# A change to a kernel

A Trainium2 kernel in Tile. Each change is traced through the code before it is run; then its result is given, and at the end why.

## The inputs

From the reference program:

~~~python
D_MODEL = 1024
BATCH = 1
SEQ = 256
DEPTH = 1
N_MEM = 256
CONV_CH = D_MODEL
CONV_WIDTH = 31
N_HEADS = 8
HEAD_DIM = D_MODEL // N_HEADS
ATTN_W = N_HEADS * HEAD_DIM
IDX_HEADS = 8
IDX_DIM = 64
TOPK_MAX = 256
Q_BLOCK = 128
X_HEADS = 4
X_HEAD_DIM = 128
X_W = X_HEADS * X_HEAD_DIM
D_FF = 4 * D_MODEL
EPS = 1e-6
IN_SIZES = (CONV_CH, CONV_CH, ATTN_W, ATTN_W, ATTN_W, IDX_HEADS * IDX_DIM, IDX_DIM, IDX_HEADS, D_MODEL, D_MODEL)
IN_WIDTH = sum(IN_SIZES)
kernel_name = "hybrid_conformer_dsa_gated_block"
_drawn_inputs = setup_inputs
def setup_inputs(seed: int = 0) -> dict:
    key = jax.random.key(seed)
    ks = jax.random.split(key, 24)
    f32 = jnp.float32
    def w(k, shape, fan_in):
        return jax.random.normal(k, shape, f32) * (fan_in ** -0.5)
    def gain(k, shape):
        return 1.0 + 0.02 * jax.random.normal(k, shape, f32)
    def bias(k, shape):
        return 0.02 * jax.random.normal(k, shape, f32)
    return {
        "x": jax.random.normal(ks[0], (BATCH, SEQ, D_MODEL), f32),
        "mem": jax.random.normal(ks[1], (BATCH, N_MEM, D_MODEL), f32),
        "norm_mix_g": gain(ks[2], (DEPTH, D_MODEL)),
        "w_in": w(ks[3], (DEPTH, D_MODEL, IN_WIDTH), D_MODEL),
        "b_gate": bias(ks[4], (DEPTH, 2 * D_MODEL)),
        "conv_w": w(ks[5], (DEPTH, CONV_WIDTH, CONV_CH), CONV_WIDTH),
        "conv_b": bias(ks[6], (DEPTH, CONV_CH)),
        "conv_ln_g": gain(ks[7], (DEPTH, CONV_CH)),
        "conv_ln_b": bias(ks[8], (DEPTH, CONV_CH)),
        "w_conv_out": w(ks[9], (DEPTH, CONV_CH, D_MODEL), CONV_CH),
        "w_attn_out": w(ks[10], (DEPTH, ATTN_W, D_MODEL), ATTN_W),
        "w_mix_out": w(ks[11], (DEPTH, D_MODEL, D_MODEL), D_MODEL),
        "norm_x_g": gain(ks[12], (DEPTH, D_MODEL)),
        "norm_mem_g": gain(ks[13], (DEPTH, D_MODEL)),
        "wx_q": w(ks[14], (DEPTH, D_MODEL, X_W), D_MODEL),
        "wx_kv": w(ks[15], (DEPTH, D_MODEL, 2 * X_W), D_MODEL),
        "wx_o": w(ks[16], (DEPTH, X_W, D_MODEL), X_W),
        "norm_ffn_g": gain(ks[17], (DEPTH, D_MODEL)),
        "w_ff1": w(ks[18], (DEPTH, D_MODEL, D_FF), D_MODEL),
        "w_ff2": w(ks[19], (DEPTH, D_FF, D_MODEL), D_FF),
        "norm_final_g": gain(ks[20], (D_MODEL,)),
    }
def setup_inputs(seed=0):
    import zlib
    import numpy as np
    out = dict(_drawn_inputs(seed))
    spreads = {}
    factors = {'norm_mix_g': 3.263,
     'b_gate': 8.0,
     'conv_b': 3.866,
     'conv_ln_g': 7.228,
     'conv_ln_b': 8.0,
     'norm_x_g': 8.0,
     'norm_mem_g': 8.0,
     'norm_ffn_g': 9.772,
     'norm_final_g': 8.86}
    for name, (base, spread) in spreads.items():
        noise = np.random.default_rng([zlib.crc32(name.encode()), seed]).standard_normal(out[name].shape)
        drawn = base * np.exp(spread * noise) if base else spread * noise
        out[name] = __import__('jax').numpy.asarray(drawn.astype(out[name].dtype))
    for name, factor in factors.items():
        out[name] = (out[name] * factor).astype(out[name].dtype)
    return out
~~~

## The kernel

This version passes the check below. Parts that the changes do not touch are left out, as marked.

~~~python
from contextlib import ExitStack
import concourse.bass as bass
import concourse.tile as tile
from concourse import mybir
from concourse.masks import make_identity
from concourse._compat import with_exitstack
F32 = mybir.dt.float32
F32R = mybir.dt.float32r
BF16 = mybir.dt.bfloat16
AF = mybir.ActivationFunctionType
ALU = mybir.AluOpType
AX = mybir.AxisListType
PSUM = bass.MemoryType.PSUM
P = 128
D = 1024
S = 256
# ... lines 17 to 22 stand in the diff
K_TOP = 64
IDX_SCALE = float((8 ** -0.5) * (64 ** -0.5))
ATT_SCALE = float(HD ** -0.5)
NEG_FILL = -1.0e38
NEG_TAKEN = -3.4e38
NEG_BIAS = -1.0e30
STREAM = (
    [("xk", i) for i in range(2)]
    + [("conv", i) for i in range(4)]
    + [("qi", i) for i in range(2)]
# ... lines 33 to 37 left out
    + [("ga", i) for i in range(4)]
    + [("ao", i) for i in range(4)]
    + [("co", i) for i in range(4)]
    + [("mix", i) for i in range(4)]
    + [("xq", i) for i in range(2)]
    + [("xv", i) for i in range(2)]
    + [("xo", i) for i in range(2)]
    + [("f1", 0), ("f1", 1)]
    + [(n, i) for i in range(14) for n, i in (("f1", i + 2), ("f2", i))]
# ... lines 47 to 57 stand in the diff
    def __getattr__(self, name):
        fn = getattr(self.engine, name)
        def call(*args, **kwargs):
            out = kwargs["out"] if "out" in kwargs else args[0]
            n = 1
            for d in out.shape[1:]:
                n *= d
            self.total += self.price(n, args, kwargs)
# ... lines 66 to 82 stand in the diff
    highs = ctx.enter_context(tc.tile_pool(name="highs", bufs=HALVES))
    lows = ctx.enter_context(tc.tile_pool(name="lows", bufs=HALVES))
    work = ctx.enter_context(tc.tile_pool(name="work", bufs=2))
    small = ctx.enter_context(tc.tile_pool(name="small", bufs=4))
    psum = ctx.enter_context(tc.tile_pool(name="psum", bufs=2, space=PSUM))
    def t8(name, dt=F32, shape=(P, KT, S)):
        return big.tile(list(shape), dt, tag="t8", bufs=12, name=name)
    def w2(name, dt=F32, shape=(P, 512)):
        return work.tile(list(shape), dt, tag="w2", bufs=8, name=name)
    def bank(tag, bufs, name):
        return psum.tile([P, 512], F32, tag=tag, bufs=bufs, name=name)
    def ps_mm(name):
        return bank("mm", 2, name)
    def ps_acc(name):
# ... lines 97 to 106 stand in the diff
        nload[0] += 1
        key = STREAM[c]
        raw = t8(f"raw{c}", F32, (P, N_CHUNK)) if c in EARLY else raws.tile([P, N_CHUNK], F32, tag="raw", name=f"raw{c}")
        n = KT * NK if key[0] == "ki" else N_CHUNK
# ... lines 111 to 121 stand in the diff
            whole[key] = raw.rearrange("p (k n) -> p k n", k=2 * KT)
            return
        parts = 1 if key[0] == "ki" else 2
        for q in range(parts):
            ns = slice(q * n // parts, (q + 1) * n // parts)
            high_jobs.append(lambda ns=ns, q=q, last=q == parts - 1: high(key, c, raw, ns, q, last))
    def high(key, c, raw, ns, q, last):
        n = ns.stop - ns.start
        hi = highs.tile([P, N_CHUNK // 2], F32R, tag="hi", name=f"hi{c}_{q}")[:, :n]
        lo = lows.tile([P, N_CHUNK // 2], F32R, tag="lo", name=f"lo{c}_{q}")[:, :n]
# ... lines 132 to 145 left out
    nsplit, nused, held = [0], [0], [1]
    def weights(kind, i, half, kt):
        key = (kind, i, half)
        while key not in prepared:
            split_high()
            split_low()
        nused[0] += 1
        return [w.rearrange("p (k n) -> p k n", k=kt) for w in prepared.pop(key)]
    chains, fill, turn, done = [], [], [0], []
    waiting = [False]
    def split_ahead():
        if not waiting[0]:
            split_low()
        split_high()
    def tick():
# ... lines 161 to 169 stand in the diff
        turn[0] = q
        q.pop(0)()
        if not q:
            fill.remove(q)
    def finish(chain):
        while chain in chains:
            tick()
    def start(gen):
        chains.append(gen)
        return gen
    def split(hi, lo, src):
        act(hi, src, AF.Copy)
        dve.tensor_tensor(out=lo, in0=src, in1=hi.bitcast(F32), op=ALU.subtract)
    def mm3(ps, ah, al, bh, bl, start, stop, skip=False):
# ... lines 184 to 231 stand in the diff
    cw = cst.tile([P, KT, TAPS], F32, name="cw")
# ... lines 233 to 242 stand in the diff
    zero = w2("zero")
    nc.vector.memset(zero, 0.0)
    zero_r = cst.tile([P, 512], F32R, name="zero_r")
    nc.vector.tensor_copy(zero_r, zero)
    ident = cst.tile([P, P], F32, name="ident")
    make_identity(nc, ident)
    half = cst.tile([P, 2], F32, name="half")
    nc.gpsimd.memset(half, -0.5)
    onesd = cst.tile([P, P], F32, name="onesd")
    nc.gpsimd.memset(onesd, 1.0 / D)
    table = cst.tile([P, 1], F32, name="table")
    nc.gpsimd.memset(table, 0.0)
    ki2 = cst.tile([P, S], F32, name="ki2")
# ... lines 256 to 262 stand in the diff
        nc.gpsimd.tensor_tensor(out=rs, in0=ms, in1=half, op=ALU.pow)
        return rs
    def row_square(src, rb, ss):
        junk = w2(f"junk_{src.name if hasattr(src, 'name') else ''}{rb}", BF16, (P, D))
        act(junk, src[:, rb, :], AF.Square, accum_out=ss[:, rb : rb + 1])
    def rsqrt(sums, name):
        ps = ps_aux(f"ps_{name}")
        for rb in range(2):
            pe.matmul(ps[:, 2 * rb : 2 * rb + 2], sums[:, rb * P : rb * P + P], onesd[:, :2], start=True, stop=True)
        ms = small.tile([P, 2], F32, tag="ms", name=f"ms_{name}")
        dve.tensor_scalar(ms, ps[:, :4].rearrange("p (r t) -> p r t", r=2)[:, :, 0], EPS, None, ALU.add)
        return power(ms, name)
    def spread(cols, name):
        ps = ps_aux(f"ps_{name}")
        for rb in range(2):
            pe.transpose(ps[:, rb * P : rb * P + P], cols[:, rb : rb + 1].to_broadcast([P, P]), ident)
        return ps[:, :S]
    def scaled_parts(hi, lo, src, gain):
        act(hi, src, AF.Copy, scale=gain)
        dve.scalar_tensor_tensor(out=lo, in0=src, scalar=gain, in1=hi.bitcast(F32), op0=ALU.mult, op1=ALU.subtract)
# ... lines 283 to 289 stand in the diff
        pe.matmul(ps[:, :S], whole[("xk", i)][:, ct * KT + kt, :], mem_t[:, kt, :], start=kt == 0, stop=kt == KT - 1)
# ... lines 291 to 298 stand in the diff
        row_square(x_rm, rb, ss)
    for rb in range(2):
        ms = small.tile([P, 1], F32, tag="ms1", name=f"ms_n{rb}")
        dve.tensor_scalar(ms, ss[:, rb : rb + 1], 1.0 / D, EPS, ALU.mult, ALU.add)
        rs = small.tile([P, 1], F32, tag="rs1", name=f"rs_n{rb}")
        nc.gpsimd.tensor_tensor(out=rs, in0=ms, in1=half[:, 0:1], op=ALU.pow)
        dve.tensor_scalar(x_rm[:, rb, :], x_rm[:, rb, :], rs[:, 0:1], None, ALU.mult)
    for ct in range(2):
        act(kx[:, ct, :], psk[ct][:, :S], AF.Copy)
# ... lines 308 to 310 left out
    for kt in range(KT):
        mem_keys(psk[0], 1, 0, kt)
    for rb in range(2):
        for kt in range(KT):
            pe.transpose(ptn[kt // 2][:, (kt % 2) * S + rb * P : (kt % 2) * S + rb * P + P],
                         x_rm[:, rb, kt * P : kt * P + P], ident)
# ... lines 317 to 325 stand in the diff
        act(kx[:, 2 + ct, :], psk[ct][:, :S], AF.Copy)
    split_high()
    pe.total = dve.total = 0.0
    rs_m = cst.tile([P, 2], F32, name="rs_m")
    mrb = cst.tile([P, S], F32, name="mrb")
    def memory():
        mem_rm = t8("mem_rm", F32, (P, 2, D))
        nc.sync.dma_start(mem_rm, mem.rearrange("(r p) d -> p r d", p=P))
        yield
        yield
        yield
        ss = small.tile([P, 2], F32, tag="ss", name="ss_m")
        for rb in range(2):
            row_square(mem_rm, rb, ss)
            yield
        dve.tensor_scalar(ss, ss, 1.0 / D, EPS, ALU.mult, ALU.add)
        nc.gpsimd.tensor_tensor(out=rs_m, in0=ss, in1=half, op=ALU.pow)
        yield
        act(mrb, spread(rs_m, "mrb"), AF.Copy)
    mem2 = []
    def memory_parts():
        mem_t = t8("mem_t2")
# ... lines 348 to 381 stand in the diff
        sg = w2(f"sg{i}", F32, (P, S))
        act(sg, psg[:, :S], AF.Sigmoid)
        tick()
        psa = conv_tile(i, 1)
# ... lines 386 to 399 stand in the diff
    tile_b(ps, wk, n2)
    for j in range(2):
        act(ki2[j * 64 : j * 64 + 64, :], ps[:64, :S], AF.Copy)
    wi_t = w2("wi_t", F32, (P, S))
    act(wi_t[64:NK, :], ps[64:NK, :S], AF.Copy, scale=IDX_SCALE)
    tick()
    wi = cst.tile([P, 2, 8], F32, name="wi")
    bias = [cst.tile([P, P * (qb + 1)], F32, name=f"bias{qb}") for qb in range(2)]
# ... lines 408 to 423 left out
    def index_scores():
        ps = ps_aux("ps_wi")
        for rb in range(2):
            pe.transpose(ps[:, rb * 8 : rb * 8 + 8], wi_t[64:NK, rb * P : rb * P + P], ident[64:NK, 64:NK])
        dve.tensor_copy(wi, ps[:, :16].rearrange("p (r h) -> p r h", r=2))
        for qb in range(2):
# ... lines 430 to 432 left out
            for g in range(4 // per):
                banks = [ps_acc(f"ps_idx{qb}{g}{j}").rearrange("p (a n) -> p a n", a=per) for j in range(2)]
                for a in range(per):
                    for j in range(2):
                        rows = slice(64 * j, 64 * j + 64)
                        pe.matmul(banks[j][:, a, :], qi_t[rows, per * g + a, qb * P : qb * P + P], ki2[rows, :nk],
                                  start=True, stop=True)
                for j in range(2):
# ... lines 441 to 443 left out
                    for a in range(per):
                        h = 2 * (per * g + a) + j
                        if h == 0:
                            dve.tensor_scalar(score, rl[:, a, :], wi[:, qb, 0:1], None, ALU.mult)
                        else:
                            dve.scalar_tensor_tensor(out=score, in0=rl[:, a, :], scalar=wi[:, qb, h : h + 1], in1=score,
                                                     op0=ALU.mult, op1=ALU.add)
            causal(score, qb, NEG_FILL)
            yield
            fill.insert(0, choose(qb, score))
    start(index_scores())
# ... lines 455 to 462 stand in the diff
            wh, wl = weights(kind, 2 * hf + q // 2, q % 2, 2)
            split_ahead()
            for rb in range(2):
# ... lines 466 to 472 stand in the diff
            if q == 3 and ready is not None:
                ready.append(True)
            tick()
    act(table, table, AF.Exp)
    v_rm = t8("v_rm", F32, (P, 2, D))
    for hf in range(2):
        form_a("v", hf, n2, v_rm, (1.0, 1.0))
# ... lines 480 to 489 stand in the diff
        for c, cs in enumerate(pairs):
            dve.tensor_tensor(out=acc[:, cs, :], in0=acc[:, cs, :], in1=mub, op=ALU.subtract)
            sq = vs if c == 0 else w2(f"sq_vr{c}", F32, (P, 2, S))
            act(sq, acc[:, cs, :], AF.Square)
            if c > 1:
                dve.tensor_tensor(out=vs, in0=vs, in1=before, op=ALU.add)
            before = sq
        waiting[0] = True
        yield
        waiting[0] = False
        dve.tensor_tensor(out=vs, in0=vs, in1=before, op=ALU.add)
        dve.tensor_tensor(out=vs[:, 0, :], in0=vs[:, 0, :], in1=vs[:, 1, :], op=ALU.add)
        yield
        rs = rsqrt(vs[:, 0, :], "vr")
        yield
        while not gates:
            yield
        act(table, table, AF.Silu)
        rsb = spread(rs, "rsb").unsqueeze(1).to_broadcast([P, 2, S])
        for c, cs in enumerate(pairs):
            dve.tensor_tensor(out=acc[:, cs, :], in0=acc[:, cs, :], in1=rsb, op=ALU.mult)
            for t in (2 * c, 2 * c + 1):
                act(acc[:, t, :], acc[:, t, :], AF.Silu, scale=lng[:, t : t + 1], bias=lnb[:, t : t + 1])
        normed.append(True)
        for c in range(4):
# ... lines 515 to 523 stand in the diff
        ps = ps_acc(f"ps_s{h}")
        pe.matmul(ps[:, 0:P], q[:, 0:P], k[:, 0:P], start=True, stop=True)
        pe.matmul(ps[:, P : 3 * P], q[:, P:S], k, start=True, stop=True)
        t = w2(f"att_t{h}", F32, (P, 3 * P))
        mx = small.tile([P, 2], F32, tag="mx", name=f"mx{h}")
        sm = small.tile([P, 2], F32, tag="sm", name=f"sm{h}")
        for qb in range(2):
            dve.tensor_tensor_reduce(out=t[:, parts[qb]], in0=ps[:, parts[qb]], in1=bias[qb], scale=1.0,
                                     scalar=-3.0e38, op0=ALU.add, op1=ALU.max, accum_out=mx[:, qb : qb + 1])
        dve.tensor_scalar(mx, mx, -ATT_SCALE, None, ALU.mult)
# ... lines 534 to 543 left out
        yield
# ... lines 545 to 547 left out
        ptr = w2(f"ptr{h}", F32, (P, 3 * P))
        act(ptr, pt[:, : 3 * P], AF.Copy)
        yield
        po = ps_aux(f"ps_o{h}")
        hs = slice(h * HD, h * HD + HD)
# ... lines 553 to 568 stand in the diff
    gates = []
    def gate_sigmoid():
        while len(headed) < NH:
            yield
        act(table, table, AF.Sigmoid)
        for c in range(4):
            cs = slice(2 * c, 2 * c + 2)
            act(ga_t[:, cs, :], ga_t[:, cs, :], AF.Sigmoid)
            if c == 1:
# ... lines 578 to 616 stand in the diff
            self.late, self.late_parts = late, []
            self.name, self.due, self.sums = name, [], w2(f"sums_{name}", F32, (P, 2, S))
        def pair(self, ct):
            src = h_t[:, ct : ct + 2, :]
            if ct == 0:
                act(self.sums, src, AF.Square)
                return
            sq = w2(f"sq_{self.name}{ct}", F32, (P, 2, S))
            act(sq, src, AF.Square)
# ... lines 626 to 630 left out
        def add(self):
# ... lines 632 to 638 left out
        def by_row(self, ps, parts, exponent=-0.5):
# ... lines 640 to 644 left out
            for rb in range(2):
                dve.tensor_scalar(ms[:, rb : rb + 1], ps[rb][:, 0:1], EPS, None, ALU.add)
            if exponent == -0.5:
                return power(ms, self.name)
            dve.reciprocal(ms, ms)
            return ms
    def residual(x2, g):
        def go(ct, ps):
# ... lines 653 to 663 stand in the diff
            if ct % 2 == 1:
                sq_x.pair(ct - 1)
            else:
                sq_x.add()
        return go
# ... lines 669 to 683 stand in the diff
        yield
        dve.tensor_scalar(sc, rs, ATT_SCALE, None, ALU.mult)
        dve.tensor_scalar(nsc, rs, -ATT_SCALE, None, ALU.mult)
        scale_x.append(True)
    scale_x, valued = [], []
    def cross_head(h):
        yield
        while not scale_x:
            yield
        ps = ps_acc(f"ps_xs{h}").rearrange("p (r n) -> p r n", r=2)
        for rb in range(2):
# ... lines 695 to 700 left out
        for rb in range(2):
# ... lines 702 to 705 left out
        for rb in range(2):
# ... lines 707 to 709 left out
        for rb in range(2):
            for kb in range(2):
                pe.transpose(pt[:, kb, rb * P : rb * P + P], p[:, rb, kb * P : kb * P + P], ident)
        ptr = w2(f"xptr{h}", F32, (P, 2, S))
        act(ptr, pt, AF.Copy)
        yield
        while not valued:
            yield
# ... lines 718 to 733 stand in the diff
        banks = [ps_acc(f"ps_{name}{c}") for c in range(4)]
        banks_of.update({ct: banks[ct // 2].rearrange("p (j n) -> p j n", j=2) for ct in range(KT)})
        return [banks[ct // 2][:, (ct % 2) * S : (ct % 2) * S + S] for ct in range(KT)]
    def form_c(kind, i, dst, x2, ks):
        for k in range(2):
            w = weights(kind, i, k, 1)
            split_ahead()
            if kind == "xo":
# ... lines 742 to 748 stand in the diff
        w = [weights(kind, i, k, 1) for k in range(2)]
        held[0] = 2
        for ct in range(0, KT, 2):
# ... lines 752 to 764 stand in the diff
    lows_of = []
    sq_f = Squares("ff")
    def xo_residual(ct):
# ... lines 768 to 780 stand in the diff
    h_rm = t8("h_rm", F32, (P, 2, D))
    g_out = t8("g_out", F32, (P, D))
    nc.sync.dma_start(g_out, gout.partition_broadcast(P))
    r2 = []
    def ff_scale():
        for ct in range(0, KT, 2):
            sq_f.pair(ct)
            yield
            sq_f.add()
        sq_f.fold(True)
        yield
        yield
        r2.append(sq_f.by_row([ps_aux(f"ps_ff{rb}")[:, :2] for rb in range(2)], [sq_f.sums[:, 0, :]], -1))
        for rb in range(2):
            for hf in range(2):
                yield
                ps = ps_aux(f"ps_hr{rb}{hf}")
                for j in range(4):
                    pe.transpose(ps[:, j * P : j * P + P], h_t[:, 4 * hf + j, rb * P : rb * P + P], ident)
                act(h_rm[:, rb, hf * 512 : hf * 512 + 512], ps, AF.Copy)
# ... lines 801 to 809 stand in the diff
    def ff1(c):
        parts = t8(f"fs{c}", F32R, (P, 4, S))
        jobs = []
        def after(ct, ps):
            jobs.append(start(activation(ps, ct, parts[:, ct % 2, :], parts[:, 2 + ct % 2, :])))
        if c == 0:
            form_b_late("f1", c, f2, after, ps_of=ps_aux)
        else:
            form_b("f1", c, f2, after)
        return parts[:, :2, :], parts[:, 2:, :], jobs
# ... lines 820 to 827 stand in the diff
    rs = small.tile([P, 2], F32, tag="rso", name="rs_o")
    def last_residual(rb, n, lo, hi):
        h = h_rm[:, rb, lo:hi]
        dve.scalar_tensor_tensor(out=h, in0=dst[rb][lo // 512][:, lo % 512 : lo % 512 + hi - lo],
                                 scalar=r2[0][:, rb : rb + 1], in1=h, op0=ALU.mult, op1=ALU.add)
        junk = w2(f"junk_o{rb}{n}")
        act(junk[:, : hi - lo], h, AF.Square, scale=1.0 / 32, accum_out=ss[:, rb, n : n + 1])
# ... lines 835 to 841 left out
    def last_norm(rb):
# ... lines 843 to 845 left out
        scale = rs[:, rb : rb + 1]
        for n, (lo, hi) in enumerate(((0, 352), (352, 704), (704, D))):
            cols = hg[:, rb, lo:hi]
# ... lines 849 to 868 left out
    ws = {(c, k): weights("f2", c, k, 1) for c in (14, 15) for k in range(2)}
    for rb in range(2):
        for n, lo, hi in ((0, 0, 512), (2, 512, D)) if rb == 0 else ((0, 0, 512), (1, 512, 768), (2, 768, D)):
# ... lines 872 to 875 left out
def _stream(np, w):
    w_in = w["w_in"]
    a, g, q, k, v, qi = (w_in[:, o : o + n] for o, n in
                         ((0, D), (D, D), (2 * D, D), (3 * D, D), (4 * D, D), (5 * D, 512)))
    gc, ga = w_in[:, 5704 : 5704 + D], w_in[:, 6728 : 6728 + D]
    def cols(m, i):
        return m[:, i * 256 : i * 256 + 256].reshape(KT, P, 2, P).transpose(2, 0, 1, 3).reshape(2 * KT, P, P)
    def quarter(m, i, nkt):
        hf, kq = divmod(i, nkt // 4)
        return m[kq * 512 : kq * 512 + 512, hf * 512 : hf * 512 + 512].reshape(4, P, 512)
    out = np.empty((len(INDEX), P, KT * S), np.float32)
    for (kind, i), n in INDEX.items():
# ... lines 888 to 905 left out
def kernel(**inputs):
# ... lines 907 to 912 left out
    def cols(v):
# ... lines 914 to 923 left out
    args = [nc.dram_tensor(f"in_{n}_dram", a.shape, mybir.dt.from_np(a.dtype), kind="ExternalInput").ap()
            for n, a in arrays.items()]
    args.append(nc.dram_tensor("out_0_dram", (2, P, D), F32, kind="ExternalOutput").ap())
# ... lines 927 to 931 left out
~~~

## The check

Each version is built for the chip and then run in the instruction-level simulator with its race detector on. The run must end, and the outputs must be finite and agree with the reference within bounds. A version can fail by a data race, a semaphore race, a deadlock, NaN or inf, wrong values, a read of memory that it has not written, or a refusal by the build. The simulator fills memory that was never written with NaN and refuses most reads of bytes that still belong to an earlier tile. Tile gives a tile its slot at its first write; tiles of one tag take their slots in the order in which the code first writes them, while other ready work may be reordered; a deadlock over slots is found when the kernel is built.

## Change 1, to the kernel above

~~~diff
--- before.py
+++ after.py
@@ -17,6 +17,7 @@
 KT = D // P
 EPS = 1e-6
 TAPS = 31
+ADDED = (13, 12)
 NH = 8
 HD = 128
 XH = 4
@@ -47,11 +48,12 @@
     + [("f2", 14), ("f2", 15)]
 )
 INDEX = {c: n for n, c in enumerate(c for c in STREAM if c[0] != "ki")}
+BY_BANK = (0, 2, 4, 6, 1, 3, 5, 7)
 NK = 72
 N_CHUNK = KT * S
 HALVES = 6
-EARLY = (3, STREAM.index(("co", 0)))
-WHOLE = (("xk", 0), ("xk", 1), ("co", 0))
+EARLY = (3,)
+WHOLE = (("xk", 0), ("xk", 1))
 class Counted:
     def __init__(self, engine, price):
         self.engine, self.price, self.total = engine, price, 0.0
@@ -66,17 +68,21 @@
             return fn(*args, **kwargs)
         return call
 def pe_price(n, args, kwargs):
-    return n / 2.4 * (1 if args[1].dtype == F32R else 4)
+    return n / 2.4 + 13 if args[1].dtype == F32R else n / 0.6
 def dve_price(n, args, kwargs):
     pointer = any(isinstance(a, bass.AP) and a.shape[-1] == 1 for a in list(args[2:]) + list(kwargs.values()))
-    return n / 0.96 + (125 if pointer else 70)
+    return n / 0.96 + (200 if pointer else 155)
+def act_price(n, args, kwargs):
+    return n / 1.4 + 200 + 95 * any(isinstance(a, bass.AP) for a in kwargs.values())
 @with_exitstack
 def block_kernel(ctx, tc, x, xt, mem, memt, wst, wki, vecs, convw, gout, out):
     nc = tc.nc
     ctx.enter_context(tc.manual_schedule())
     pe = Counted(nc.tensor, pe_price)
     dve = Counted(nc.vector, dve_price)
-    act = nc.scalar.activation
+    scalar = Counted(nc.scalar, act_price)
+    def act(*args, **kwargs):
+        return scalar.activation(*args, **kwargs)
     cst = ctx.enter_context(tc.tile_pool(name="cst", bufs=1))
     big = ctx.enter_context(tc.tile_pool(name="big", bufs=1))
     raws = ctx.enter_context(tc.tile_pool(name="raws", bufs=3))
@@ -97,10 +103,28 @@
         return bank("acc", 4, name)
     def ps_aux(name):
         return bank("aux", 2, name)
+    class Pair:
+        def __init__(self, name, kts=KT):
+            self.tiles = [t8(f"{name}{n}", F32R, (P, 4, 2, S)) for n in range(kts // 4)]
+        def hi(self, kt, n=1):
+            t = self.tiles[kt // 4][:, kt % 4 : kt % 4 + n, 0, :]
+            return t[:, 0, :] if n == 1 else t
+        def lo(self, kt, n=1):
+            t = self.tiles[kt // 4][:, kt % 4 : kt % 4 + n, 1, :]
+            return t[:, 0, :] if n == 1 else t
+        def both(self, kt):
+            return self.tiles[kt // 4][:, kt % 4, :, :].rearrange("p a n -> p (a n)")
+    class Parts:
+        def __init__(self, h, l):
+            self.h, self.l = h, l
+        def hi(self, kt):
+            return self.h[:, kt, :]
+        def lo(self, kt):
+            return self.l[:, kt, :]
     prepared, whole = {}, {}
     nload = [0]
     high_jobs, low_jobs = [], []
-    def load(parts=1, by_kt=False, before=lambda q: None):
+    def load(parts=1, before=lambda q: None):
         if nload[0] >= len(STREAM):
             return
         c = nload[0]
@@ -111,11 +135,6 @@
         src = wki if key[0] == "ki" else wst[INDEX[key]]
         for q in range(parts):
             before(q)
-            if by_kt:
-                ns = slice(q * n // parts // 2, (q + 1) * n // parts // 2)
-                nc.sync.dma_start(raw.rearrange("p (c m) -> p c m", c=2)[:, :, ns],
-                                  src.rearrange("p (c m) -> p c m", c=2)[:, :, ns])
-                continue
             ns = slice(q * n // parts, (q + 1) * n // parts)
             nc.sync.dma_start(raw[:, ns], src[:, ns])
         if key in WHOLE:
@@ -161,9 +180,16 @@
         for c in list(chains):
             if next(c, "end") == "end":
                 chains.remove(c)
-        while (len(fill) > 1 or (fill and (len(done) > 5 or nused[0] < 5))) and dve.total < pe.total - 1000:
+        nturn[0] += 1
+        while (len(fill) > 1 or (fill and (len(done) > 5 or nused[0] < 5))) and dve.total < pe.total - 700:
             fill_one()
+        for g in groups:
+            while g.ready() and scalar.total < pe.total:
+                g.product()
+            g.finish()
         dve.total = max(dve.total, pe.total - 2000)
+        scalar.total = max(scalar.total, pe.total - 2000)
+    nturn, groups = [0], []
     def fill_one():
         some = [q for q in fill[:3] if q is not turn[0]] or fill
         q = some[0] if len(some[0]) < 10 and len(fill) > 3 else max(some, key=len)
@@ -184,48 +210,45 @@
         pe.matmul(ps, ah, bh, start=start, stop=False, skip_group_check=skip)
         pe.matmul(ps, ah, bl, start=False, stop=False, skip_group_check=skip)
         pe.matmul(ps, al, bh, start=False, stop=stop, skip_group_check=skip)
-    def tile_b(ps, w, x2, kts=range(KT)):
+    def tile_b(ps, w, x2, kts=range(KT), wide=False, first=0, last=KT - 1):
         ps = ps[: w[0].shape[2]]
         for kt in kts:
-            mm3(ps[:, :S], w[0][:, kt, :], w[1][:, kt, :], x2[0][:, kt, :], x2[1][:, kt, :], kt == 0, kt == KT - 1)
-    def form_b(kind, i, x2, after):
+            if wide:
+                pe.matmul(ps, w[0][:, kt, :], x2.both(kt), start=kt == first, stop=False, skip_group_check=True)
+                pe.matmul(ps[:, :S], w[1][:, kt, :], x2.hi(kt), start=False, stop=kt == last, skip_group_check=True)
+            else:
+                mm3(ps[:, :S], w[0][:, kt, :], w[1][:, kt, :], x2.hi(kt), x2.lo(kt), kt == first, kt == last)
+    def form_b(kind, i, x2, after, wide=True):
         for ct in range(2):
             w = weights(kind, i, ct, KT)
             split_ahead()
             ps = ps_mm(f"ps_{kind}{i}{ct}")
-            tile_b(ps, w, x2)
-            after(2 * i + ct, ps[:, :S])
+            tile_b(ps, w, x2, wide=wide)
+            after(2 * i + ct, ps if wide else ps[:, :S])
             tick()
-    def form_b_late(kind, i, x2, after, cuts=(KT - 1,), ps_of=None):
+    def form_b_late(kind, i, x2, after, cuts=(KT - 1,), ps_of=None, wide=True):
         ws, banks = [], []
         held[0] = 2
         for ct in range(2):
             ws.append(weights(kind, i, ct, KT))
             split_ahead()
-            banks.append((ps_of or ps_mm)(f"ps_{kind}{i}{ct}")[:, :S])
-            tile_b(banks[ct], ws[ct], x2, range(cuts[0]))
+            banks.append((ps_of or ps_mm)(f"ps_{kind}{i}{ct}"))
+            tile_b(banks[ct], ws[ct], x2, range(cuts[0]), wide)
         for lo, hi in zip(cuts, (*cuts[1:], KT)):
             for ct in range(2):
-                tile_b(banks[ct], ws[ct], x2, range(lo, hi))
+                tile_b(banks[ct], ws[ct], x2, range(lo, hi), wide)
         for ct in range(2):
-            after(2 * i + ct, banks[ct])
+            after(2 * i + ct, banks[ct] if wide else banks[ct][:, :S])
             tick()
         held[0] = 1
-    def form_b_whole(kind, i, x, after, cuts):
-        w = whole[(kind, i)]
-        banks = [ps_acc(f"ps_{kind}{i}{ct}")[:, :S] for ct in range(2)]
-        for lo, hi in zip((0, *cuts), (*cuts, KT)):
-            for ct in range(2):
-                for kt in range(lo, hi):
-                    pe.matmul(banks[ct], w[:, ct * KT + kt, :], x[:, kt, :], start=kt == 0, stop=kt == KT - 1)
-            split_ahead()
-            if hi == KT:
-                load()
-            tick()
-        for ct in range(2):
-            after(2 * i + ct, banks[ct])
-    def copy_to(dst):
-        return lambda ct, ps: act(dst[:, ct, :], ps, AF.Copy)
+    def total(dst, ps, bias=None):
+        if bias is None:
+            act(dst, ps[:, S:], AF.Copy)
+        else:
+            act(dst, ps[:, S:], AF.Identity, bias=bias)
+        dve.tensor_tensor(out=dst, in0=ps[:, :S], in1=dst, op=ALU.add)
+    def total_to(dst):
+        return lambda ct, ps: total(dst[:, ct, :], ps)
     vec = cst.tile([P, 72], F32, name="vec")
     nc.scalar.dma_start(vec, vecs)
     bgc, bga, cvb, lng, lnb, g_mix, g_mem, g_x, g_ffn = (vec[:, 8 * j : 8 * j + 8] for j in range(9))
@@ -233,10 +256,12 @@
     mem_t = t8("mem_t")
     x_rm = t8("x_rm", F32, (P, 2, D))
     def load_rows(q):
-        for rb in range(2 * q):
-            nc.sync.dma_start(x_rm[:, rb, :], x[rb * P : (rb + 1) * P, :])
-    load(4, True, lambda q: nc.sync.dma_start(mem_t[:, 2 * q : 2 * q + 2, :], memt[:, 2 * q : 2 * q + 2, :]))
-    load(2, False, load_rows)
+        nc.sync.dma_start(x_rm[:, q, :], x[q * P : (q + 1) * P, :])
+    def load_memory(q):
+        for kt in ((0,), (2, 4), (6,), ())[q]:
+            nc.sync.dma_start(mem_t[:, kt : kt + 2, :], memt[:, kt : kt + 2, :])
+    load(4, load_memory)
+    load(2, load_rows)
     load(2)
     nc.sync.dma_start(cw, convw.rearrange("p (k t) -> p k t", k=KT))
     load()
@@ -256,7 +281,7 @@
     nc.scalar.activation(half, half, AF.Sigmoid, bias=0.0, scale=0.0)
     nc.gpsimd.memset(half, -0.5)
     ps = ps_aux("ps_warm")
-    for j in range(5):
+    for j in range(9):
         nc.tensor.matmul(ps, zero_r[:, :P], zero_r, start=True, stop=True)
     def power(ms, name):
         rs = small.tile([P, 2], F32, tag="rs", name=f"rs_{name}")
@@ -283,7 +308,7 @@
     kv = t8("kv", F32, (P, 2, XH * S))
     kx = kv[:, 0, :].rearrange("p (h n) -> p h n", h=XH)
     vx = kv[:, 1, :].rearrange("p (r n) -> p r n", r=2)
-    n2 = t8("n_h", F32R), t8("n_l", F32R)
+    n2 = Pair("n")
     ss = small.tile([P, 2], F32, tag="ss", name="ss_n")
     ptn = [ps_acc(f"pt_n{c}") for c in range(4)]
     def mem_keys(ps, i, ct, kt):
@@ -291,8 +316,8 @@
     for kt in range(KT):
         dve.tensor_scalar(mem_t[:, kt, :], mem_t[:, kt, :], g_mem[:, kt : kt + 1], None, ALU.mult)
     psk = [ps_mm(f"ps_xk0{ct}") for ct in range(2)]
-    for kt in range(KT):
-        for ct in range(2):
+    for ct in range(2):
+        for kt in range(KT):
             mem_keys(psk[ct], 0, ct, kt)
     load()
     for rb in range(2):
@@ -317,9 +342,8 @@
     for kt in range(KT):
         mem_keys(psk[1], 1, 1, kt)
     load()
-    for kt in range(KT):
-        scaled_parts(n2[0][:, kt, :], n2[1][:, kt, :], ptn[kt // 2][:, (kt % 2) * S : (kt % 2) * S + S],
-                     g_mix[:, kt : kt + 1])
+    for kt in BY_BANK:
+        scaled_parts(n2.hi(kt), n2.lo(kt), ptn[kt // 2][:, (kt % 2) * S : (kt % 2) * S + S], g_mix[:, kt : kt + 1])
     split_high()
     split_low()
     for ct in range(2):
@@ -348,34 +372,69 @@
         nc.sync.dma_start(mem_t, memt)
         yield
         yield
-        mem2.extend((t8("mem_h", F32R), t8("mem_l", F32R)))
+        mem2.append(Pair("mem"))
         for kt in range(KT):
-            scaled_parts(mem2[0][:, kt, :], mem2[1][:, kt, :], mem_t[:, kt, :], g_mem[:, kt : kt + 1])
+            scaled_parts(mem2[0].hi(kt), mem2[0].lo(kt), mem_t[:, kt, :], g_mem[:, kt : kt + 1])
             yield
     u = t8("u")
     acc = t8("acc")
-    usum = cst.tile([P, S], F32, tag="sums", bufs=2, name="usum")
+    added = t8("added")
+    prod = t8("prod", F32, (P, 2, 4, S))
+    nc.gpsimd.memset(prod[:, :, :, : TAPS - 1], 0.0)
+    nc.gpsimd.memset(acc[:, :, 0:1], 0.0)
+    usum = cst.tile([P, 2, S], F32, name="usum")
+    summed = []
+    class Group:
+        def __init__(self, g):
+            self.g, self.ts = g, range(4 * g, 4 * g + 4)
+            self.left = [(s, t) for s in range(TAPS - 1, TAPS - 1 - ADDED[g], -1) for t in range(4)]
+            self.singles = 4 * (TAPS - 1 - ADDED[g])
+            self.issued, self.open = -2, False
+        def ready(self):
+            return self.open and self.left and (self.left[0][1] or nturn[0] >= self.issued + 2)
+        def product(self):
+            s, t = self.left.pop(0)
+            j, r = TAPS - 1 - s, self.ts[t]
+            act(prod[:, self.g, t, s:], u[:, r, : S - s], AF.Copy, scale=cw[:, r, j : j + 1])
+            if t == 3:
+                nc.gpsimd.dma_start(added[:, self.ts[0] : self.ts[0] + 4, :].rearrange("p t n -> p (t n)"),
+                                    prod[:, self.g, :, :].rearrange("p t n -> p (t n)"), accum_op=ALU.add)
+                self.issued = nturn[0]
+        def finish(self, now=False):
+            if not self.open or self.left or self.singles or not (now or nturn[0] >= self.issued + 2):
+                return
+            self.open = False
+            half = [acc[:, self.ts[0] + 2 * h : self.ts[0] + 2 * h + 2, :] for h in range(2)]
+            both = acc[:, self.ts[0] : self.ts[0] + 4, :]
+            dve.tensor_tensor(out=both, in0=both, in1=added[:, self.ts[0] : self.ts[0] + 4, :], op=ALU.add)
+            pair = w2(f"usum{self.g}", F32, (P, 2, S))
+            dve.tensor_tensor(out=pair, in0=half[0], in1=half[1], op=ALU.add)
+            dve.tensor_tensor(out=usum[:, self.g, :], in0=pair[:, 0, :], in1=pair[:, 1, :], op=ALU.add)
+            summed.append(self.g)
+            if len(summed) == 2:
+                dve.tensor_tensor(out=usum[:, 0, :], in0=usum[:, 0, :], in1=usum[:, 1, :], op=ALU.add)
+                start(layer_norm())
+    groups.extend(Group(g) for g in range(2))
     def tap(t, s):
         def go():
-            j = TAPS - 1 - s
+            w = cw[:, t, TAPS - 1 - s : TAPS - s]
             if s == 0:
-                act(acc[:, t, :], u[:, t, :], AF.Identity, scale=cw[:, t, j : j + 1], bias=cvb[:, t : t + 1])
+                act(added[:, t, :], u[:, t, :], AF.Identity, scale=w, bias=cvb[:, t : t + 1])
+                return
+            if s == 1:
+                dve.tensor_scalar(acc[:, t, s:], u[:, t, : S - s], w, None, ALU.mult)
             else:
-                dve.scalar_tensor_tensor(out=acc[:, t, s:], in0=u[:, t, : S - s], scalar=cw[:, t, j : j + 1],
-                                         in1=acc[:, t, s:], op0=ALU.mult, op1=ALU.add)
-            if s == TAPS - 1:
+                dve.scalar_tensor_tensor(out=acc[:, t, s:], in0=u[:, t, : S - s], scalar=w, in1=acc[:, t, s:],
+                                         op0=ALU.mult, op1=ALU.add)
+            groups[t // 4].singles -= 1
+            if s == TAPS - 1 - ADDED[t // 4]:
                 done.append(t)
-                if len(done) == KT:
-                    start(layer_norm())
-                if len(done) > 1:
-                    nc.gpsimd.tensor_tensor(out=usum, in0=usum if len(done) > 2 else acc[:, done[0], :],
-                                            in1=acc[:, t, :], op=ALU.add)
         return go
     def conv_tile(i, half):
         w = weights("conv", i, half, KT)
         split_ahead()
         ps = ps_mm(f"ps_conv{i}{half}")
-        tile_b(ps, w, n2)
+        tile_b(ps, w, n2, BY_BANK if i == half == 0 else range(KT))
         return ps
     def conv_in(i):
         psg = conv_tile(i, 0)
@@ -386,14 +445,16 @@
         dve.tensor_tensor(out=u[:, i, :], in0=psa[:, :S], in1=sg, op=ALU.mult)
         tick()
         tap(i, 0)()
-        fill.append([tap(i, s) for s in range(1, TAPS)])
+        fill.append([tap(i, s) for s in range(1, TAPS - ADDED[i // 4])])
+        if i % 4 == 3:
+            groups[i // 4].open = True
     for i in range(4):
         conv_in(i)
         if i == 1:
             start(memory())
     qi_t = t8("qi_t", F32, (P, 4, S))
     for i in range(2):
-        form_b("qi", i, n2, copy_to(qi_t))
+        form_b("qi", i, n2, total_to(qi_t))
     wk = weights("ki", 0, 0, KT)
     split_ahead()
     ps = ps_mm("ps_ki")
@@ -455,8 +516,11 @@
     for i in range(4, 8):
         conv_in(i)
     gc_t = t8("gc_t")
+    def after_gc(ct, ps):
+        total(gc_t[:, ct, :], ps, bgc[:, ct : ct + 1])
+        act(gc_t[:, ct, :], gc_t[:, ct, :], AF.Sigmoid)
     for i in range(4):
-        form_b("gc", i, n2, lambda ct, ps: act(gc_t[:, ct, :], ps, AF.Sigmoid, bias=bgc[:, ct : ct + 1]))
+        form_b("gc", i, n2, after_gc)
     def form_a(kind, hf, x2, dst, scale, ready=None):
         accs = [ps_acc(f"ps_{kind}{hf}{rb}") for rb in range(2)]
         for q in range(4):
@@ -466,7 +530,7 @@
                 rows = slice(rb * P, rb * P + P)
                 for k in range(2):
                     kt = 2 * q + k
-                    mm3(accs[rb], x2[0][:, kt, rows], x2[1][:, kt, rows], wh[:, k, :], wl[:, k, :],
+                    mm3(accs[rb], x2.hi(kt)[:, rows], x2.lo(kt)[:, rows], wh[:, k, :], wl[:, k, :],
                         kt == 0, kt == KT - 1)
                 if q == 3:
                     act(dst[:, rb, hf * 512 : hf * 512 + 512], accs[rb], AF.Copy, scale=scale[rb])
@@ -480,10 +544,10 @@
     u2 = []
     normed = []
     def layer_norm():
-        u2.extend((t8("u_h", F32R), t8("u_l", F32R)))
+        u2.append(Pair("u2"))
         yield
         mub = ps_aux("ps_mub")[:, :S]
-        pe.matmul(mub, onesd, usum, start=True, stop=True)
+        pe.matmul(mub, onesd, usum[:, 0, :], start=True, stop=True)
         mub = mub.unsqueeze(1).to_broadcast([P, 2, S])
         vs = w2("vs", F32, (P, 2, S))
         pairs = [slice(2 * c, 2 * c + 2) for c in range(4)]
@@ -515,9 +579,10 @@
             yield
             parts_of(pairs[c])
     def parts_of(cs):
-        dve.tensor_copy(u2[0][:, cs, :], acc[:, cs, :])
-        dve.tensor_tensor(out=u2[1][:, cs, :], in0=acc[:, cs, :], in1=u2[0][:, cs, :].bitcast(F32), op=ALU.subtract)
-    o2 = t8("o_h", F32R), t8("o_l", F32R)
+        hi = u2[0].hi(cs.start, 2)
+        dve.tensor_copy(hi, acc[:, cs, :])
+        dve.tensor_tensor(out=u2[0].lo(cs.start, 2), in0=acc[:, cs, :], in1=hi.bitcast(F32), op=ALU.subtract)
+    o2 = Pair("o")
     parts = (slice(0, P), slice(P, 3 * P))
     def head(h, q, k):
         yield
@@ -553,16 +618,16 @@
         pe.matmul(po[:, 0:P], v_rm[:, 0, hs], ptr[:, 0:P], start=True, stop=True)
         pe.matmul(po[:, P:S], v_rm[:, 0, hs], ptr[:, P : 2 * P], start=True, stop=False)
         pe.matmul(po[:, P:S], v_rm[:, 1, hs], ptr[:, 2 * P : 3 * P], start=False, stop=True)
-        split(o2[0][:, h, :], o2[1][:, h, :], po[:, :S])
+        split(o2.hi(h), o2.lo(h), po[:, :S])
         headed.append(h)
     heads, headed = [], []
     def qk(name):
         return big.tile([P, 2, S], F32, tag="qk", bufs=4, name=name)
     for i in range(4):
         q, k = qk(f"q{i}"), qk(f"k{i}")
-        form_b("q", i, n2, lambda ct, ps: act(q[:, ct % 2, :], ps, AF.Copy))
+        form_b("q", i, n2, lambda ct, ps: total(q[:, ct % 2, :], ps))
         def after_k(ct, ps):
-            act(k[:, ct % 2, :], ps, AF.Copy)
+            total(k[:, ct % 2, :], ps)
             heads.append(start(head(ct, q[:, ct % 2, :], k[:, ct % 2, :])))
         form_b("k", i, n2, after_k)
     ga_t = t8("ga_t")
@@ -578,39 +643,40 @@
                 yield
         gates.append(True)
     for i in range(4):
-        form_b("ga", i, n2, lambda ct, ps: act(ga_t[:, ct, :], ps, AF.Identity, bias=bga[:, ct : ct + 1]))
+        form_b("ga", i, n2, lambda ct, ps: total(ga_t[:, ct, :], ps, bga[:, ct : ct + 1]))
     start(gate_sigmoid())
     for c in heads:
         finish(c)
     ya = t8("ya")
     for i in range(4):
-        form_b("ao", i, o2, copy_to(ya))
+        form_b("ao", i, o2, total_to(ya))
     while fill:
         fill_one()
+    for g in groups:
+        while g.open and g.left:
+            g.product()
+        g.finish(True)
     while not normed:
         tick()
     h_t = t8("h_t")
     nc.sync.dma_start(h_t, xt)
-    m2 = t8("mix_h", F32R), t8("mix_l", F32R)
+    m2 = Pair("mix")
     low_due = []
     def gated(ct, ps):
         dve.tensor_tensor(out=gc_t[:, ct, :], in0=ps, in1=gc_t[:, ct, :], op=ALU.mult)
         dve.tensor_tensor(out=gc_t[:, ct, :], in0=gc_t[:, ct, :], in1=ga_t[:, ct, :], op=ALU.add)
-        act(m2[0][:, ct, :], gc_t[:, ct, :], AF.Copy)
+        act(m2.hi(ct), gc_t[:, ct, :], AF.Copy)
         if low_due:
             low_due.pop()()
-        low_due.append(lambda: dve.tensor_tensor(out=m2[1][:, ct, :], in0=gc_t[:, ct, :],
-                                                 in1=m2[0][:, ct, :].bitcast(F32), op=ALU.subtract))
+        low_due.append(lambda: dve.tensor_tensor(out=m2.lo(ct), in0=gc_t[:, ct, :], in1=m2.hi(ct).bitcast(F32),
+                                                 op=ALU.subtract))
         if ct < KT - 1:
             gate_branch(ct + 1)
     def gate_branch(ct):
         dve.tensor_tensor(out=ga_t[:, ct, :], in0=ya[:, ct, :], in1=ga_t[:, ct, :], op=ALU.mult)
     gate_branch(0)
     for i in range(4):
-        if i == 0:
-            form_b_whole("co", i, acc, gated, (2, 4, 6))
-        else:
-            form_b("co", i, u2, gated)
+        form_b("co", i, u2[0], gated, False)
     low_due.pop()()
     class Squares:
         def __init__(self, name, late=KT - 2):
@@ -653,11 +719,11 @@
             if ct == 3:
                 dve.tensor_tensor(out=kx, in0=kx, in1=mrb.unsqueeze(1).to_broadcast([P, XH, S]), op=ALU.mult)
             dve.tensor_tensor(out=h_t[:, ct, :], in0=ps, in1=h_t[:, ct, :], op=ALU.add)
-            act(x2[0][:, ct, :], h_t[:, ct, :], AF.Copy, scale=g[:, ct : ct + 1])
+            act(x2.hi(ct), h_t[:, ct, :], AF.Copy, scale=g[:, ct : ct + 1])
             if low_due:
                 low_due.pop()()
             low_due.append(lambda: dve.scalar_tensor_tensor(
-                out=x2[1][:, ct, :], in0=h_t[:, ct, :], scalar=g[:, ct : ct + 1], in1=x2[0][:, ct, :].bitcast(F32),
+                out=x2.lo(ct), in0=h_t[:, ct, :], scalar=g[:, ct : ct + 1], in1=x2.hi(ct).bitcast(F32),
                 op0=ALU.mult, op1=ALU.subtract))
             if ct == KT - 1:
                 low_due.pop()()
@@ -669,15 +735,15 @@
     sq_x = Squares("cx")
     start(memory_parts())
     act(table, table, AF.Exp)
-    c2 = t8("cx_h", F32R), t8("cx_l", F32R)
+    c2 = Pair("cx")
     for i in range(4):
         if i == 0:
-            form_b_late("mix", i, m2, residual(c2, g_x), (6, 7), ps_acc)
+            form_b_late("mix", i, m2, residual(c2, g_x), (6, 7), ps_acc, False)
         else:
-            form_b("mix", i, m2, residual(c2, g_x))
+            form_b("mix", i, m2, residual(c2, g_x), False)
     sc = small.tile([P, 2], F32, tag="sc", name="sc")
     nsc = small.tile([P, 2], F32, tag="nsc", name="nsc")
-    ox2 = t8("ox_h", F32R, (P, XH, S)), t8("ox_l", F32R, (P, XH, S))
+    ox2 = Pair("ox", XH)
     qx = t8("qx", F32, (P, XH, S))
     def cross_scale():
         rs = sq_x.by_row([ps_acc(f"ps_cx{rb}")[:, :2] for rb in range(2)], [sq_x.sums[:, 0, :]])
@@ -718,16 +784,16 @@
         po = ps_aux(f"ps_xo{h}")
         for kb in range(2):
             pe.matmul(po[:, :S], vx[:, kb, h * HD : h * HD + HD], ptr[:, kb, :], start=kb == 0, stop=kb == 1)
-        split(ox2[0][:, h, :], ox2[1][:, h, :], po[:, :S])
+        split(ox2.hi(h), ox2.lo(h), po[:, :S])
     heads = []
     def after_xq(ct, ps):
-        act(qx[:, ct, :], ps, AF.Copy)
+        total(qx[:, ct, :], ps)
         heads.append(start(cross_head(ct)))
     sq_x.fold(True)
     start(cross_scale())
     for i in range(2):
         (form_b_late if i == 0 else form_b)("xq", i, c2, after_xq)
-    form_a("xv", 0, mem2, vx, (rs_m[:, 0:1], rs_m[:, 1:2]), valued)
+    form_a("xv", 0, mem2[0], vx, (rs_m[:, 0:1], rs_m[:, 1:2]), valued)
     tick()
     banks_of = {}
     def open_banks(name):
@@ -742,7 +808,7 @@
                 split_ahead()
             for ct in range(KT):
                 cs = slice(ct * P, ct * P + P)
-                mm3(dst[ct], w[0][:, 0, cs], w[1][:, 0, cs], x2[0][:, ks + k, :], x2[1][:, ks + k, :],
+                mm3(dst[ct], w[0][:, 0, cs], w[1][:, 0, cs], x2.hi(ks + k), x2.lo(ks + k),
                     i == 0 and k == 0 and ct % 2 == 0, False)
             tick()
     def form_c_last(kind, i, dst, x2, ks, after):
@@ -752,13 +818,13 @@
             for k in range(2):
                 for t in (ct, ct + 1):
                     cs = slice(t * P, t * P + P)
-                    mm3(dst[t], w[k][0][:, 0, cs], w[k][1][:, 0, cs], x2[0][:, ks + k, :], x2[1][:, ks + k, :],
+                    mm3(dst[t], w[k][0][:, 0, cs], w[k][1][:, 0, cs], x2.hi(ks + k), x2.lo(ks + k),
                         False, k == 1 and t % 2 == 1)
             after(ct)
             if ct % 4 == 2:
                 tick()
         held[0] = 1
-    f2 = t8("ff_h", F32R), t8("ff_l", F32R)
+    f2 = Pair("ff")
     dst = open_banks("xo")
     form_c("xo", 0, dst, ox2, 0)
     finish(heads[3])
@@ -768,13 +834,13 @@
         cs = slice(ct, ct + 2)
         dve.tensor_tensor(out=h_t[:, cs, :], in0=banks_of[ct], in1=h_t[:, cs, :], op=ALU.add)
         for t in (ct, ct + 1):
-            act(f2[0][:, t, :], h_t[:, t, :], AF.Copy, scale=g_ffn[:, t : t + 1])
+            act(f2.hi(t), h_t[:, t, :], AF.Copy, scale=g_ffn[:, t : t + 1])
         if lows_of:
             lows_of.pop()()
         def low():
             for t in (ct, ct + 1):
-                dve.scalar_tensor_tensor(out=f2[1][:, t, :], in0=h_t[:, t, :], scalar=g_ffn[:, t : t + 1],
-                                         in1=f2[0][:, t, :].bitcast(F32), op0=ALU.mult, op1=ALU.subtract)
+                dve.scalar_tensor_tensor(out=f2.lo(t), in0=h_t[:, t, :], scalar=g_ffn[:, t : t + 1],
+                                         in1=f2.hi(t).bitcast(F32), op0=ALU.mult, op1=ALU.subtract)
         lows_of.append(low)
     form_c_last("xo", 1, dst, ox2, 2, xo_residual)
     lows_of.pop()()
@@ -801,9 +867,8 @@
     start(ff_scale())
     def activation(ps, ct, sh, sl):
         t = w2(f"ft{ct}", F32, (P, S))
-        act(t, ps, AF.Relu)
-        yield
-        dve.tensor_tensor(out=t, in0=t, in1=t, op=ALU.mult)
+        total(t, ps)
+        dve.scalar_tensor_tensor(out=t, in0=t, scalar=0.0, in1=t, op0=ALU.max, op1=ALU.mult)
         act(sh, t, AF.Copy)
         yield
         dve.tensor_tensor(out=sl, in0=t, in1=sh.bitcast(F32), op=ALU.subtract)
@@ -820,8 +885,9 @@
     pending = [ff1(0), ff1(1)]
     dst = [[ps_acc(f"ps_ff{rb}{hf}") for hf in range(2)] for rb in range(2)]
     def ff2(c, k, w, x2, rb, hf, cs=slice(0, 512)):
+        x2 = Parts(*x2[:2])
         rows, cols = slice(rb * P, rb * P + P), slice(hf * 512 + cs.start, hf * 512 + cs.stop)
-        mm3(dst[rb][hf][:, cs], x2[0][:, k, rows], x2[1][:, k, rows], w[0][:, 0, cols], w[1][:, 0, cols],
+        mm3(dst[rb][hf][:, cs], x2.hi(k)[:, rows], x2.lo(k)[:, rows], w[0][:, 0, cols], w[1][:, 0, cols],
             c == 0 and k == 0, c == 15 and k == 1, cs.start > 0)
     hg = t8("hg", F32, (P, 2, D))
     ss = small.tile([P, 2, 3], F32, tag="sso", name="ss_o")
~~~

### Trace

**Step 1. The hunks, in order.**
- Constants: `ADDED`, `BY_BANK`; `EARLY` and `WHOLE` lose `("co", 0)`.
- Prices change, and ACT is now counted through `scalar`.
- `Pair` and `Parts` appear, with hi and lo halves interleaved in `t8` tiles. `load` loses `by_kt`.
- `tick` gains `nturn` and a loop over `groups`.
- `tile_b`, `form_b`, `form_b_late` gain `wide`; `form_b_whole` goes; `total` sums two bank halves.
- The loads of `mem_t` and `x_rm` are re-cut; there are 9 warm-up matmuls; `n2` is a `Pair`; xk loops ct-outer.
- Convolution: new `added`, `prod` (`t8`), `Group`, an accumulating DMA, and `usum` as [P, 2, S].
- gc, q, k, ga, ao, xq, qi and ff1 use `total`. co 0 now uses `form_b` on `u2[0]`.
- The ff activation becomes max(t,0)*t.

**Step 2. Wide matmul.** `pe.matmul(ps, w[0][:, kt, :], x2.both(kt), start=kt == first, ...)` writes 512 fp32 columns, exactly one bank. Then `pe.matmul(ps[:, :S], w[1]..., x2.hi(kt), start=False, stop=kt == last)` adds to the left half.
- kt=0: the bank's bits are cleared and all 512 columns are written; the second matmul finds set bits and adds.
- kt=4: both add.
- kt=7: both add, and the narrow one stops.

Left is wh·xh + wl·xh, right is wh·xl, the same three terms as `mm3`. The Trainium skill's PSUM page says one `first_mm` clears the whole bank on the quadrants written. Only this group lives in the bank, so no other sum loses its bits. `both` is `[:, kt % 4, :, :]`, 2·256 contiguous elements.

**Step 3. `total`.** `act(dst, ps[:, S:], AF.Copy)` and then `dve.tensor_tensor(out=dst, in0=ps[:, :S], in1=dst)`. Could ACT and DVE read one bank at once, a collision? DVE also reads `dst`, which ACT writes, so the second waits for the first. DVE has one PSUM input. Every wide caller passes the full `ps`; co and mix pass `wide=False` and receive `ps[:, :S]`, which `gated` and `residual` expect.

**Step 4. Order of kt.** `BY_BANK` starts with 0 and ends with 7, so `start` at 0 and `stop` at 7 still bracket the group in `conv_tile(0, 0)`. In `form_b_late`, ranges 0..6 then 7 (for mix 0, with cuts `(6, 7)`, 0..5, then 6, then 7) with `wide` fifth in position match the signature.

**Step 5. First loads.** `load_memory`: q=0 loads kt 0–1, q=1 loads 2–5, q=2 loads 6–7, q=3 nothing. All eight are covered. `load_rows` over q=0,1 covers both row blocks. Both are written before use.

**Step 6. Taps, counted.** Group 0, ADDED 13: products take s=30 down to 18; DVE taps take s=1..17; s=0 goes to ACT. That is 13+17+1=31. `singles` = 4·17 = 68, matched by 4 queues of `range(1, 18)`. Group 1: 12+18+1=31 and `singles` 72.

`acc` column 0 is memset, and s=1 initialises columns 1..255. `prod` columns 0..29 are memset. First product s=30 writes 30.., next s=29 writes 29..; columns below s are still zero because s falls. Last, s=18, leaves 0..17 zero. No NaN enters.

**Step 7. The accumulating DMA.** The Trainium skill's DMA page makes accumulate GpSimd-only and warns that overlapping accumulates lose additions. The issue is `nc.gpsimd.dma_start(..., accum_op=ALU.add)`, so the engine is legal. Can two accumulates of one group overlap? The next step's `act(prod[:, self.g, t, s:], ...)` overwrites what the earlier DMA reads, so it waits for that DMA's completion. The next DMA waits for those ACT writes. The chain holds even in the back-to-back loop `while g.open and g.left: g.product()`. Group 0 and group 1 touch disjoint columns. `added` is first written by `tap(i, 0)()`, before `open = True`.

**Step 8. Slots of `t8`, 12.** At ga: kv, n×2, u, acc, added, prod, gc_t, v_rm, o×2, ga_t = 12. qi_t and mem_rm have ended. `ya` needs one more, but n×2 end with the last ga tile and v_rm with the heads. u2 is first written only after `gates`. Exactly full, with no cycle seen. Later `ox2` takes one tile instead of two.

**Step 9. co 0 on u2.** `normed.append(True)`, `for c in range(4): yield; parts_of(pairs[c])`: u2 fills over four ticks after `normed`. Earlier `form_b_whole` read `acc` during those ticks. Now `form_b("co", 0, u2[0], ...)` reads all eight kt at once, and `while not normed: tick()` alone does not ensure that u2 is written. So is `normed` reached by ao's tick 4 of 8?

`gate_sigmoid` ends in about ao tick 2, `layer_norm` passes Silu in tick 2 or 3, and parts follow in four more ticks, by 7. That holds if `layer_norm` already waits at `while not gates`, which takes about five ticks after the groups finish. So the groups must finish near the end of ga.

Budget by price to ga's end: PE conv 46, qi and ki 14, gc 22, v 22, qk 44, ga 22, index 5, heads 15: about 190 µs. DVE: taps 140·457 ns = 64, `total` 15, conv products 3, index 6, choose about 10, heads 10 to 19, finishing 5, and lows about 74 if they run on DVE: about 187 to 196. The lines of choose, of parts of `head` and of the low split are left out, so the margin cannot be fixed.

**Step 10. Products' pace.** One s per two turns: group 1 needs about 24 turns after conv 7, and gc, v, qk, ga give 40. ACT is not the limit by turns.

**Step 11. Remaining places.** `scalar=0.0, op0=ALU.max, op1=ALU.mult` gives relu². `hi(cs.start, 2)` has shape [P, 2, S]. `lo` of c2 and f2 is complete, since `low_due.pop()()` and `lows_of.pop()()` run before xq and f1. `mem2[0]` and `Parts` give the `hi`/`lo` used by `form_a` and `ff2`. `groups` and `nturn` exist before the first tick. `usum[:, 0, :]` holds the sum of both groups before `layer_norm` starts.

**Step 12. Weighing.** Arithmetic, banks, accumulates and slots close. The riskiest access is co 0's read of u2. It closes only if `parts_of(pairs[c])` runs within ao's eight ticks, which the budget allows narrowly: taps fall from 240 to 140 on DVE, and nothing else printed gates them. If it slips, a read of unwritten u2 comes first. A pass is forecast with real doubt on that point.

Verdict before the run: it passes the check (chance of passing: 62 in 100).

### Result

The version read memory that it had not written, or went out of bounds.

~~~text
RuntimeError: Attempt to read data for sbuf tensor u21_2517 (id: 302) accessed memory that's potentially conflicting with
  - u_255 (line 95, id: 42)
~~~

## Trying a fix

Step 9 found it. `u21_2517` is the second tile of `Pair("u2")`, holding kt 4 to 7; its refused bytes still belong to `u_255`, so `pairs[2]` or `pairs[3]` was unwritten when co 0 read them. Moving `normed.append(True)` behind all four `parts_of` calls makes the wait cover them.

~~~diff
--- before.py
+++ after.py
@@ -575,8 +575,8 @@
             for t in (2 * c, 2 * c + 1):
                 act(acc[:, t, :], acc[:, t, :], AF.Silu, scale=lng[:, t : t + 1], bias=lnb[:, t : t + 1])
-        normed.append(True)
         for c in range(4):
             yield
             parts_of(pairs[c])
+        normed.append(True)
     def parts_of(cs):
         hi = u2[0].hi(cs.start, 2)
~~~

`while not normed: tick()` now ends only after the last `parts_of`, so every kt of `u2[0]` is written before co 0 in program order. Both u2 tiles are then also written before `h_t`; `n`, `v_rm`, `u`, `added` and `prod` have ended, so the 12 slots hold them. `gates` and `layer_norm` still advance by ticks, so the loop ends. What remains is a fault hidden behind the refused read, in wrong values or a race. Chance of passing: 85 in 100.

The patched version passed the check.

The run bears out that the wait ended before the last part was issued, and shows no further fault; the patched version was not run on a chip. The patch cures the fault with one moved line and keeps the whole change. It orders a little more than before: when parts are still pending after ao, the `h_t` load and co 0's matmuls on kt already split now follow all four parts in the code.

## Why change 1 failed

Program order decides. A matmul issued ahead of the `parts_of` that should feed it can take no dependency on that later write, and `form_b` reads all eight kt before its own first `tick()`. Before the change, `form_b_whole` read `acc`, and its four `tick()` calls matched the four parts, so `u2` was complete for co 1. A chip would multiply whatever bytes lay there (not run).

The trace in hindsight. Step 9 found the read and even said that `while not normed: tick()` "alone does not ensure that u2 is written". It then let a time estimate close it: "passes Silu in tick 2 or 3, and parts follow in four more ticks, by 7". With at least one part missing after ao's eight ticks, the flag came in tick 5 or later, so that estimate was false.

The printed code needed no estimate. The loop exists for the case where the flag is late, and `while fill: fill_one()` with `g.finish(True)` before it may start `layer_norm` only after ao. In that case the loop ends in the very tick that sets the flag, with no part written. The four ticks of the removed `form_b_whole` were the cover; step 9 mentions them, but puts only the estimate in their place. The patched version passes with the flag set after the parts, whatever tick that is.

Step 12 ranked the same read as the riskiest access and still forecast a pass. Its "which the budget allows narrowly" did not follow: step 9's 187 to 196 µs on DVE straddles the 190 µs on PE, and step 9 itself says that the margin cannot be fixed. Its "nothing else printed gates them" was also false: the parts wait for `layer_norm`, which starts only when both groups have finished, and a group finishes only when its products are done. `tick()` issues those only under `g.ready() and scalar.total < pe.total`.

To carry over. When a change makes a consumer read a buffer that a generator fills over several ticks, check that the flag it waits on is set after the last write. If the flag is set earlier, count the ticks that the code still supplies between the flag and each read; the removed code may have supplied them.
